# A change to a kernel

A Trainium2 kernel in Tile. Each change is traced through the code before it is run; then its result is given, and at the end why.

## The inputs

From the reference program:

~~~python
D_MODEL = 1024
BATCH = 1
SEQ = 256
DEPTH = 2
GRID_W = 64
CTX_LEN = 256
EPS = 1e-6
N_MOD = 9
D_FF = 2816
CONV_A_W = 256
CONV_A_K = 3
SGU_W = 256
SGU_GROUPS = 4
SGU_GROUP_W = SGU_W // SGU_GROUPS
CHUNK = 128
DA_HEADS = 4
DA_HEAD_DIM = 64
DA_W = DA_HEADS * 2 * DA_HEAD_DIM
ROPE_BASE = 10000.0
ROPE_NF = DA_HEAD_DIM // 4
Q_BLOCK = 128
CONF_W = 256
CONF_K = 31
N_BRANCH = 4
A_OFF = 0
B_OFF = A_OFF + 3 * CONV_A_W
Q_OFF = B_OFF + 2 * SGU_W
K_OFF = Q_OFF + DA_W
V_OFF = K_OFF + DA_W
D_OFF = V_OFF + DA_W
G_OFF = D_OFF + 2 * CONF_W
IN_COLS = G_OFF + N_BRANCH * D_MODEL
kernel_name = "hybrid_gated_mixers_dit_block"
_drawn_inputs = setup_inputs
def setup_inputs(seed: int = 0) -> dict:
    key = jax.random.key(seed)
    ks = iter(jax.random.split(key, 32))
    def nrm(shape, scale):
        return scale * jax.random.normal(next(ks), shape, jnp.float32)
    L, D = DEPTH, D_MODEL
    return {
        "x": nrm((BATCH, SEQ, D), 1.0),
        "c": nrm((BATCH, D), 1.0),
        "ctx": nrm((BATCH, CTX_LEN, D), 1.0),
        "c_ctx": nrm((D,), 1.0),
        "w_ada": nrm((L, D, N_MOD * D), 0.5 * D ** -0.5),
        "b_ada": nrm((L, N_MOD * D), 0.02),
        "norm_g": 1.0 + nrm((L, 3, D), 0.02),
        "ffn1_w1": nrm((L, D, D_FF), D ** -0.5),
        "ffn1_w3": nrm((L, D, D_FF), D ** -0.5),
        "ffn1_w2": nrm((L, D_FF, D), D_FF ** -0.5),
        "ffn2_w1": nrm((L, D, D_FF), D ** -0.5),
        "ffn2_w3": nrm((L, D, D_FF), D ** -0.5),
        "ffn2_w2": nrm((L, D_FF, D), D_FF ** -0.5),
        "w_in": nrm((L, D, IN_COLS), D ** -0.5),
        "conv_a_w": nrm((L, CONV_A_K, CONV_A_W), CONV_A_K ** -0.5),
        "w_a_out": nrm((L, CONV_A_W, D), CONV_A_W ** -0.5),
        "sgu_w": nrm((L, SGU_GROUPS, CHUNK, CHUNK), CHUNK ** -0.5),
        "sgu_b": nrm((L, SGU_GROUPS, CHUNK), 0.02),
        "w_b_out": nrm((L, SGU_W, D), SGU_W ** -0.5),
        "lam_p": nrm((L, 4, DA_HEAD_DIM), 0.1),
        "subln_g": 1.0 + nrm((L, 2 * DA_HEAD_DIM), 0.02),
        "w_c_out": nrm((L, DA_W, D), DA_W ** -0.5),
        "conf_dw": nrm((L, CONF_K, CONF_W), CONF_K ** -0.5),
        "conf_db": nrm((L, CONF_W), 0.02),
        "conf_ln_g": 1.0 + nrm((L, CONF_W), 0.02),
        "conf_ln_b": nrm((L, CONF_W), 0.02),
        "w_d_out": nrm((L, CONF_W, D), CONF_W ** -0.5),
        "w_o": nrm((L, D, D), D ** -0.5),
        "final_g": 1.0 + nrm((D,), 0.02),
    }
def setup_inputs(seed=0):
    import zlib
    import numpy as np
    out = dict(_drawn_inputs(seed))
    spreads = {}
    factors = {'norm_g': 4.042,
     'sgu_b': 41.232,
     'lam_p': 8.0,
     'subln_g': 64.0,
     'conf_db': 55.934,
     'conf_ln_g': 64.0,
     'conf_ln_b': 64.0,
     'final_g': 7.633}
    for name, (base, spread) in spreads.items():
        noise = np.random.default_rng([zlib.crc32(name.encode()), seed]).standard_normal(out[name].shape)
        drawn = base * np.exp(spread * noise) if base else spread * noise
        out[name] = jnp.asarray(drawn.astype(out[name].dtype))
    for name, factor in factors.items():
        out[name] = (out[name] * factor).astype(out[name].dtype)
    return out
~~~

## The kernel

This version passes the check below. Parts that the changes do not touch are left out, as marked.

~~~python
import itertools
from contextlib import ExitStack
import numpy as np
import concourse.bass as bass
import concourse.tile as tile
from concourse import mybir
from concourse._compat import with_exitstack
from concourse.masks import make_identity
F32 = mybir.dt.float32
F32R = mybir.dt.float32r
BF16 = mybir.dt.bfloat16
I32 = mybir.dt.int32
AF = mybir.ActivationFunctionType
ALU = mybir.AluOpType
PSUM = bass.MemoryType.PSUM
P = 128
D = 1024
KD = D // P
SEQ = 256
T = 2 * SEQ
DEPTH = 2
D_FF = 2816
KF = D_FF // P
CW = 256
CONF_K = 31
PAD = CONF_K // 2
HEADS = 4
EPS = 1e-6
NRAW, NW, NA = 6, 3, 36
NMM, NT2 = 3, 5
AHEAD, KEEP_LATE, ADA_LATE = 33, 200, 100
BACK, FRONT = 4, 3
JOIN = 2
HK = 3
DLAG = 2
LAG = 2
WARM = 20
LOADS = 3
ADA_FROM = 3
CONV = {1: 10, 2: 12}
SUBS = ((0, 8), (8, 16), (16, 22))
GC = float(np.sqrt(2.0 / np.pi))
LAM_INIT = [0.8 - 0.6 * float(np.exp(-0.3 * l)) for l in range(DEPTH)]
X_ = slice(0, SEQ)
C_ = slice(SEQ, T)
ALL = slice(0, T)
def f32(ap):
    return ap.bitcast(F32)
@with_exitstack
def backbone(ctx: ExitStack, tc: tile.TileContext, a: dict, out: bass.AP):
    nc = tc.nc
    pin = [False]
    class Engine:
        def __init__(self, e):
            self.e = e
        def __getattr__(self, name):
            f = getattr(self.e, name)
            if not pin[0]:
                return f
            def g(*x, **y):
                return tc.keep_in_program_order(f(*x, **y))
            return g
    V, S, G, PE, SP = (Engine(e) for e in (nc.vector, nc.scalar, nc.gpsimd, nc.tensor, nc.sync))
    cst = ctx.enter_context(tc.tile_pool(name="cst", bufs=1))
    act = ctx.enter_context(tc.tile_pool(name="act", bufs=1))
    wts = ctx.enter_context(tc.tile_pool(name="wts", bufs=1))
    tmp = ctx.enter_context(tc.tile_pool(name="tmp", bufs=1))
    sml = ctx.enter_context(tc.tile_pool(name="sml", bufs=1))
    psm = ctx.enter_context(tc.tile_pool(name="psm", bufs=NMM, space=PSUM))
    psx = ctx.enter_context(tc.tile_pool(name="psx", bufs=7 - NMM, space=PSUM))
    pst = ctx.enter_context(tc.tile_pool(name="pst", bufs=1, space=PSUM))
    n_ = [0]
    def nm(s):
        n_[0] += 1
        return f"{s}_{n_[0]}"
    def T2(dt=F32, tag="t2", bufs=NT2):
        return tmp.tile([P, T] if dt is not BF16 else [P, 2, T], dt, tag=tag, bufs=bufs, name=nm(tag))
    def A2(dt=F32R):
        return act.tile([P, T], dt, tag="a2", bufs=NA, name=nm("a2"))
    def HL(n):
        if 2 * n > T:
            return A2(), A2()
        t = A2()
        return t[:, :n], t[:, n:2 * n]
    def small(shape, dt=F32, tag="s", bufs=4):
        return sml.tile(shape, dt, tag=tag, bufs=bufs, name=nm(tag))
    def pmm():
        return psm.tile([P, T], F32, tag="mm", name=nm("mm"))
    def pax():
        return psx.tile([P, T], F32, tag="ax", name=nm("ax"))
    def pstat():
        return pst.tile([P, T], F32, tag="st", name=nm("st"))
    mhalf = cst.tile([P, 4], F32, name="mhalf")
    G.memset(mhalf, -0.5)
    s32 = cst.tile([P, KD, 32], F32, name="s32")
    G.memset(s32, 0.0)
    ident = cst.tile([P, P], F32, name="ident")
    make_identity(nc, ident)
    ones = cst.tile([P, 1], F32, name="ones")
    G.memset(ones, 1.0)
    cs = cst.tile([P, KD, 2], F32, name="cs")
    SP.dma_start(cs, a["cs"])
    XS = [act.tile([P, KD, SEQ], F32, tag=f"X{s}", bufs=1, name=f"X{s}") for s in range(2)]
    for s in range(2):
        for k in range(0, KD, KD // 2):
            SP.dma_start(XS[s][:, k:k + KD // 2, :], a["xT"][s][:, k:k + KD // 2, :])
    def X(m, c):
        return XS[c.start // SEQ][:, m, :]
    late = []
    def cload(name, shape, now=False):
        t = cst.tile(shape, F32, name=f"c_{name}")
        if now:
            G.dma_start(t, a[name])
        else:
            late.append((t, a[name]))
        return t
    b_ada = cload("b_ada", [P, DEPTH, 72, 2], True)
    norm_g = cload("norm_g", [P, DEPTH, 3, KD, 2], True)
    final_g = cload("final_g", [P, KD])
    rope = cload("rope", [P, 2, SEQ])
    conv_a = cload("conv_a", [P, DEPTH, 2, 3])
    conf_dw = cload("conf_dw", [P, DEPTH, 2, CONF_K])
    conf_v = cload("conf_v", [P, DEPTH, 3, 2])
    subln = cload("subln", [P, DEPTH])
    th = small([P, KD, 2], tag="sc")
    S.activation(th, cs, AF.Tanh, scale=0.5)
    V.tensor_scalar(th, th, 0.5, 0.5, ALU.mult, ALU.add)
    V.tensor_tensor(s32[:, :, 0:2], th, cs, ALU.mult)
    s_b = cst.tile([P, 2, D], F32, name="s_b")
    def late_loads():
        SP.dma_start(s_b, a["cs_b"])
        for t, src in late + list(zip(sgu_b, (a["sgu_b"][l] for l in range(DEPTH)))):
            SP.dma_start(t, src)
    def silu_b():
        for s in range(2):
            for o in range(0, D, T):
                th = T2()
                S.activation(th, s_b[:, s, o:o + T], AF.Tanh, scale=0.5)
                V.tensor_scalar(th, th, 0.5, 0.5, ALU.mult, ALU.add)
                V.tensor_tensor(s_b[:, s, o:o + T], th, s_b[:, s, o:o + T], ALU.mult)
    sgu_b = [cst.tile([P, 2, P], F32, name=f"sgub{l}") for l in range(DEPTH)]
    nlam = cst.tile([P, DEPTH], F32, name="nlam")
    sg = cst.tile([P, DEPTH], F32, name="sg")
    def constants():
        pin[0] = True
        lam_p = T2().rearrange("p (l i d) -> p l i d", l=DEPTH, i=4)
        G.dma_start(lam_p, a["lam_p"])
        lt = T2()[:, :DEPTH * 128].rearrange("p (l i d) -> p l i d", l=DEPTH, i=2)
        V.tensor_tensor(lt, lam_p[:, :, 0::2, :], lam_p[:, :, 1::2, :], ALU.mult)
        ls = small([P, DEPTH, 2], tag="ls", bufs=1)
        V.tensor_reduce(ls, lt, mybir.AxisListType.X, ALU.add)
        S.activation(ls, ls, AF.Exp)
        V.tensor_tensor(nlam, ls[:, :, 1], ls[:, :, 0], ALU.subtract)
        for l in range(DEPTH):
            V.tensor_scalar(nlam[:, l:l + 1], nlam[:, l:l + 1], -LAM_INIT[l], None, ALU.add)
            V.tensor_scalar(sg[:, l:l + 1], subln[:, l:l + 1], 1 - LAM_INIT[l], None, ALU.mult)
        pin[0] = False
    mods = [cst.tile([P, 72, 2], F32, name=f"mod{l}") for l in range(DEPTH)]
    nrm_a = [[cst.tile([P, KD, 2], F32, name=f"na{l}{i}") for i in range(3)] for l in range(DEPTH)]
    nrm_b = lambda l, i: mods[l][:, 3 * i * KD:(3 * i + 1) * KD, :]
    gate = [[cst.tile([P, KD, 2], F32, name=f"gt{l}{i}") for i in range(3)] for l in range(DEPTH)]
    def raw_load(src, n, ahead=AHEAD):
        r = wts.tile([P, 1024], F32, tag="raw", bufs=NRAW, name=nm("raw"))
        with tc.high_priority(offset=ahead):
            SP.dma_start(r[:, :n], src)
        return r
    class Weights(list):
        wide = 1024
    def split_to(hi, lo, r, o, n, prio=AHEAD, eng=None):
        with tc.high_priority(offset=prio):
            S.copy(hi[:, :n], r[:, o:o + n])
            step = T if eng is None else SEQ
            for q in range(0, n, step):
                e = min(n, q + step)
                (eng or V).tensor_tensor(lo[:, q:e], r[:, o + q:o + e], f32(hi[:, q:e]), ALU.subtract)
        return hi, lo
    def split(r, o, n, eng=None, prio=AHEAD):
        hi = wts.tile([P, 1024], F32R, tag="whi", bufs=NW, name=nm("whi"))
        lo = wts.tile([P, 1024], F32R, tag="wlo", bufs=NW, name=nm("wlo"))
        return Weights([split_to(hi, lo, r, o, n, prio, eng)])
    kept = {}
    def half_tiles(r, prio):
        w = Weights(split_to(A2(), A2(), r, x, T, prio) for x in range(0, 1024, T))
        w.wide = T
        return w
    def keep(key, src, n=2048):
        for o in range(0, n, 1024):
            r = raw_load(src[:, o:o + 1024], 1024)
            kept.setdefault(key, []).append(half_tiles(r, -KEEP_LATE))
    def pair(key, src, pinned=False):
        if key in kept:
            return kept[key]
        rs = [raw_load(src[:, o:o + 1024], 1024) for o in (0, 1024)]
        pin[0] = pinned
        ws = [split(r, 0, 1024) for r in rs]
        pin[0] = False
        return ws
    def mm3(ps, lhs, rhs, start, stop):
        (lh, ll), (rh, rl) = lhs, rhs
        PE.matmul(ps, lh, rh, start=start, stop=False)
        PE.matmul(ps, lh, rl, start=False, stop=False)
        PE.matmul(ps, ll, rh, start=False, stop=stop)
    def wk(w, k, n=P):
        i, o = divmod(k * n, w.wide)
        return tuple(x[:, o:o + n] for x in w[i])
    def cols(t, c):
        return t[0][:, c], t[1][:, c]
    def mods_ready(l, j, k):
        i, what = divmod(j, 3)
        v = mods[l][:, j * KD + k.start:j * KD + k.stop, :]
        if what == 1:
            V.scalar_tensor_tensor(nrm_a[l][i][:, k, :], v, 1.0, norm_g[:, l, i, k, :], ALU.add, ALU.mult)
        elif what == 2:
            V.tensor_scalar(gate[l][i][:, k, :], v, 1.0 if i == 1 else 0.25, None, ALU.mult)
    def ada_steps(l, js):
        for j in js:
            for k in range(KD):
                m = j * KD + k
                r = raw_load(a["w_ada"][l, m // 2][:, m % 2 * D:(m % 2 + 1) * D], D)
                with tc.high_priority(offset=-ADA_LATE):
                    for s in range(2):
                        junk = T2(BF16)
                        V.tensor_tensor_reduce(out=junk.rearrange("p a b -> p (a b)"),
                                               in0=r, in1=s_b[:, s, :], scale=1.0,
                                               scalar=0.0, op0=ALU.mult, op1=ALU.add,
                                               accum_out=mods[l][:, m, s:s + 1])
                yield
            v = mods[l][:, j * KD:(j + 1) * KD, :]
            V.tensor_tensor(v, v, b_ada[:, l, j * KD:(j + 1) * KD, :], ALU.add)
            mods_ready(l, j, slice(0, KD))
    def first_load(k):
        r = [A2(F32) for _ in range(4)]
        for x in range(4):
            SP.dma_start(r[x], a["w_ada0"][k][:, x * T:(x + 1) * T])
        return r, raw_load(a["ffn_a0"][k], 768, 0)
    def ada_first(k, r):
        ps = pax()
# ... lines 238 to 252 left out
        mods_ready(0, 1, slice(k, k + 1))
    def rsqrt(v, n):
        y = small([P, n], tag=f"ry{n}")
        G.tensor_tensor(y, v, mhalf[:, :n], ALU.pow)
        return y
    def bcast(ps, col):
        PE.matmul(ps, col.to_broadcast([P, P]), ident, start=True, stop=True)
    sq_acc = {}
    def square_in(m, c):
        key = c.start
        if key not in sq_acc:
            sq_acc[key] = tmp.tile([P, SEQ], F32, tag="ssq", bufs=2, name=nm("ssq"))
            S.activation(sq_acc[key], X(m, c), AF.Square)
            return
        sq = T2()
# ... lines 268 to 272 left out
    rms_out = []
    def rms(c, acc=None):
        if acc is None:
            acc = sq_acc.pop(c.start)
        nt = (c.stop - c.start) // P
        ps = pstat()
        for t in range(nt):
            PE.matmul(ps[:, t:t + 1], acc[:, t * P:(t + 1) * P], ones, start=True, stop=True)
        v = small([P, nt], tag="ms")
        V.tensor_scalar(v, ps[:, :nt], 1.0 / D, EPS, ALU.mult, ALU.add)
        y = rsqrt(v, nt)
        yield
        pb = pax()
        for t in range(nt):
            bcast(pb[:, t * P:(t + 1) * P], y[:, t:t + 1])
        rms_out.append(pb[:, :nt * P])
    def modulate(l, i, c, h, rb, k):
        s = c.start // SEQ
        t = T2()
        V.scalar_tensor_tensor(t[:, c], X(k, c), nrm_a[l][i][:, k, s:s + 1], rb, ALU.mult, ALU.mult)
        yield
        b = nrm_b(l, i)[:, k, s:s + 1]
        S.activation(h[k][0][:, c], t[:, c], AF.Identity, bias=b)
        V.scalar_tensor_tensor(h[k][1][:, c], t[:, c], b, f32(h[k][0][:, c]), ALU.add, ALU.subtract)
    def modulated(l, i, c, h):
        yield from rms(c)
        rb = rms_out.pop()
        for k in range(KD):
            for _ in modulate(l, i, c, h, rb, k):
                pass
            if k % HK == HK - 1:
                yield
    def h_tiles():
        return [tuple(act.tile([P, T], F32R, tag=f"h{x}", bufs=KD, name=nm("h" + x)) for x in "hl")
                for k in range(KD)]
    def residual(m, ps, l, i, c):
        for s in range(c.start // SEQ, c.stop // SEQ):
            xs = slice(s * SEQ, (s + 1) * SEQ)
            V.scalar_tensor_tensor(X(m, xs), ps[:, s * SEQ - c.start:(s + 1) * SEQ - c.start],
                                   gate[l][i][:, m, s:s + 1], X(m, xs), ALU.mult, ALU.add)
    def together(ws, h, cc):
        m = cc.stop - cc.start
        qs = [pmm() for _ in ws]
        for k in range(len(h)):
            for q, w in zip(qs, ws):
                mm3(q[:, :m], wk(w, k), cols(h[k], cc), k == 0, k == len(h) - 1)
        return qs
    def halves(c):
        return [slice(o, o + SEQ) for o in range(c.start, c.stop, SEQ)]
    pend = []
    def later(g):
        pend.append(g)
        return g
    def tick():
        for g in list(pend):
            try:
                next(g)
            except StopIteration:
                pend.remove(g)
    def settle(g):
        while g in pend:
            try:
                next(g)
            except StopIteration:
                pend.remove(g)
    def order(ms, c, front=0, back=0):
        if c.stop - c.start == SEQ:
            return [(m, c, True) for m in ms]
        x, y = halves(c)
        f, b = ms[:front], ms[len(ms) - back:]
        def apart(one):
            return [(m, x, True) for m in one] + [(m, y, m != one[-1]) for m in one[::-1]]
        return apart(f) + [(m, c, True) for m in ms[front:len(ms) - back]] + apart(b)
    class Norms:
        def __init__(self, l, i):
            self.l, self.i, self.h, self.g = l, i, None, {}
            self.left = {0: KD, SEQ: KD}
        def add(self, m, c):
            for hh in halves(c):
                square_in(m, hh)
                self.left[hh.start] -= 1
                if not self.left[hh.start]:
                    self.g[hh.start] = later(self.make(hh))
        def make(self, hh):
            self.h = self.h or h_tiles()
            return modulated(self.l, self.i, hh, self.h)
        def need(self, c):
            for hh in halves(c):
                if hh.start in self.g:
                    settle(self.g[hh.start])
            return self.h
    class Final(Norms):
        def __init__(self):
            self.h, self.g, self.left = None, {}, {0: KD}
            self.xg = [A2(F32).rearrange("p (k t) -> p k t", k=2) for _ in range(KD // 2)]
        def make(self, c):
            yield from rms(c)
            rb = rms_out.pop()
            for o in range(0, KD, 2):
                t = T2().rearrange("p (k t) -> p k t", k=2)
                V.tensor_tensor(t, self.xg[o // 2], rb.unsqueeze(1).to_broadcast([P, 2, SEQ]), ALU.mult)
                (SP if o % 4 else S).dma_start(out[:, o:o + 2, :], t)
        def add(self, m, c):
            super().add(m, c)
            S.mul(self.xg[m // 2][:, m % 2, :], X(m, c), final_g[:, m:m + 1])
    def swiglu(ps, g, cc):
        m = cc.stop - cc.start
        t = T2()
        S.activation(t[:, :m], ps[0][:, :m], AF.Tanh, scale=0.5)
        u = T2()
        V.scalar_tensor_tensor(u[:, :m], t[:, :m], 1.0, ps[0][:, :m], ALU.add, ALU.mult)
        V.tensor_tensor(u[:, :m], u[:, :m], ps[1][:, :m], ALU.mult)
        S.copy(g[0][:, cc], u[:, :m])
        V.tensor_tensor(g[1][:, cc], u[:, :m], f32(g[0][:, cc]), ALU.subtract)
    def ffn(l, f, src, c, nxt, ada=(), first=None, ahead=()):
        i = 2 * f
        pre = {}
        ada = iter(ada)
        for lo_j, hi_j in SUBS:
            g = {}
            js = list(range(lo_j, hi_j))
            if lo_j == 0 and first is not None:
                g = first()
                js = js[len(g):]
            g.update({j: HL(c.stop - c.start) for j in js})
            for j, cc, fresh in order(js, c, front=FRONT if lo_j == 0 and first is None else 0):
                h = src.need(cc)
                if c == X_ and lo_j == j == 0:
                    pre[2] = pair(None, a["ffn_a"][l, f, 2], True)
                if fresh:
                    w = pre.pop(j) if j in pre else pair(("ffn", j), a["ffn_a"][l, f, j])
                m = cc.stop - cc.start
                if lo_j == 0 and j < 2:
                    ps = together(w, h, cc)
                else:
                    ps = []
                    for y in range(2):
                        ps += together(w[y:y + 1], h, cc)
                        if first is not None or j >= ADA_FROM or lo_j:
                            next(ada, None)
                swiglu(ps, g[j], cc)
                if kept and cc.stop == c.stop and j == (0 if c == ALL else 1):
                    kept.clear()
                tick()
                if hi_j == KF and j >= hi_j - len(ahead):
                    ahead[j - hi_j]()
            nk = hi_j - lo_j
            last = hi_j == KF
            ws = {}
            qs = {}
            for n, (m, cc, fresh) in enumerate(order(list(range(KD)), c, back=BACK if last else 0)):
                for x in (range(JOIN) if n == 0 else (m,) if n >= JOIN and fresh else ()):
                    r = raw_load(a["ffn_b"][l, f, x][:, lo_j * P:hi_j * P], nk * P)
                    ws[x] = split(r, 0, nk * P)
                if n == 0:
                    qs = dict(enumerate(together([ws[x] for x in range(JOIN)], [g[lo_j + k] for k in range(nk)], cc)))
                q = qs.pop(m) if m in qs else together([ws[m]], [g[lo_j + k] for k in range(nk)], cc)[0]
                residual(m, q, l, i, cc)
                if last:
                    nxt.add(m, cc)
                else:
                    next(ada, None)
                tick()
        for _ in ada:
            pass
    def to_hl(src, n=T):
        hi, lo = HL(n)
        S.copy(hi[:, :n], src)
        V.tensor_tensor(lo[:, :n], src, f32(hi[:, :n]), ALU.subtract)
        return hi, lo
    def mix(l, nrm, c, nxt, ahead=()):
        n = c.stop - c.start
        ns = n // SEQ
        nt = n // P
        halves_c = halves(c)
        h = nrm.need(X_)
        W = SEQ + 2 * PAD
        def v3(x):
            return x[:, :n].rearrange("p (s t) -> p s t", t=SEQ)
        def feat(w, cc=c):
            return together([w], nrm.need(cc), cc)[0]
        def half(src, i):
            r = raw_load(src[:, 1024 * i:1024 * (i + 1)], 1024)
            return split(r, 0, 1024)
        cos, sin = rope[:, 0, :], rope[:, 1, :]
        swap = list(range(16, 32)) + list(range(16))
        def rotary(f, ps):
            S.copy(f, ps)
            rot = T2()
            V.stream_shuffle(rot[:, X_], f, swap)
            V.tensor_tensor(rot[:, X_], rot[:, X_], sin, ALU.mult)
            G.tensor_tensor(f, f, cos, ALU.mult)
            V.tensor_tensor(f, rot[:, X_], f, ALU.add)
        class Head:
            def __init__(self, hd):
                self.hd = hd
                self.q = HL(n)
                self.k = (A2(), A2())
                self.of = A2(F32)
            def put(self, dst, ps, cc):
                if cc.start == 0:
                    f = T2()
                    rotary(f[:, X_], ps[:, X_])
                    self.parts(dst, f[:, X_], X_)
                if cc.stop == T:
                    self.parts(dst, ps[:, C_.start - cc.start:C_.stop - cc.start], C_)
            def parts(self, dst, f, cc):
                S.copy(dst[0][:, cc], f)
                V.tensor_tensor(dst[1][:, cc], f, f32(dst[0][:, cc]), ALU.subtract)
            def put_q(self, ps, cc):
                self.put(self.q, ps, cc)
            def put_k(self, ps, cc):
                self.put(self.k, ps, cc)
        heads = {}
        def qk_fill(hd):
            src = a["w_qk"][l, hd]
            w = pair(None, src)
            heads[hd] = H = Head(hd)
            H.put_q(feat(w[0]), c)
            yield
            H.put_k(feat(w[1], ALL), ALL)
            yield
# ... lines 495 to 525 left out
        on = [None] * HEADS
# ... lines 527 to 589 left out
        def gelu2(dst, ps, m):
            s1 = T2()
            S.activation(s1[:, :m], ps, AF.Square)
            V.scalar_tensor_tensor(s1[:, :m], s1[:, :m], 1 / 0.044715, ps, ALU.add, ALU.mult)
            S.activation(s1[:, :m], s1[:, :m], AF.Tanh, scale=0.044715 * GC)
            V.scalar_tensor_tensor(dst, s1[:, :m], 1.0, ps, ALU.add, ALU.mult)
        def ln_stats(z, mv, t2):
            for t in range(2):
                st = small([P, 6], tag="bn")
                V.bn_stats(st, z[:, t * 256:(t + 1) * 256])
                V.bn_aggr(mv[:, 2 * t2 + t, :], st)
        def ln_apply(zs, mv, eps):
            vr = small([P, nt], tag="ms")
            V.tensor_scalar(vr, mv[:, :, 1], eps, None, ALU.add)
            rs = rsqrt(vr, nt)
            for t in range(nt):
                zz = zs[t // 2][:, (t % 2) * 256:(t % 2 + 1) * 256]
                V.tensor_scalar(zz, zz, mv[:, t, 0:1], rs[:, t:t + 1], ALU.subtract, ALU.mult)
        vn, u2, yb = [], [], []
# ... lines 609 to 629 left out
        def u_fill():
            w = pair(None, a["w_bu"][l])
            for ct in range(2):
                q = feat(w[ct])
                u2.append(A2(F32))
                gelu2(u2[ct][:, :n], q[:, :n], n)
                yield
        def spatial():
            ws = ws_[0]
            sb = sgu_b[l]
            for ct in range(2):
                sf = T2()
                for t2 in range(nt // 2):
                    ps = pax()
                    for t in range(2):
                        mm3(ps[:, t * 256:(t + 1) * 256],
                            cols(vn[t2], slice(t * 256 + ct * P, t * 256 + (ct + 1) * P)),
                            wk(ws, ct, 256), True, True)
                    for g in range(2):
                        rows = slice(64 * g, 64 * g + 64)
                        src = ps[rows].rearrange("p (t x) -> p t x", t=2)[:, :, g * P:(g + 1) * P]
                        dst = sf[rows, t2 * 256:(t2 + 1) * 256].rearrange("p (t x) -> p t x", t=2)
                        V.tensor_tensor(dst, src, sb[rows, ct:ct + 1, :].to_broadcast([64, 2, P]), ALU.add)
                V.scalar_tensor_tensor(sf[:, :n], sf[:, :n], 0.5, u2[ct][:, :n], ALU.mult, ALU.mult)
                yb.append(to_hl(sf[:, :n], n))
                yield
# ... lines 656 to 661 left out
        accs, yd = [], []
        def padded():
            pd = tmp.tile([P, 2, W], F32, tag="pad", bufs=2, name=nm("pad"))
            G.memset(pd, 0.0)
            return pd
        def d_fill():
            for ct in range(2):
                w = pair(None, a["w_d"][l, ct])
                pa = feat(w[0])
                yield
                pb = feat(w[1])
                t = T2()
                S.activation(t[:, :n], pb[:, :n], AF.Tanh, scale=0.5)
                pd = padded()
                V.scalar_tensor_tensor(pd[:, :ns, PAD:PAD + SEQ], v3(t), 1.0, v3(pa), ALU.add, ALU.mult)
                accs.append(A2(F32))
                taps.append(taps_of(pd, v3(accs[ct]), ct))
                yield
        taps, done = [], []
        def taps_of(pd, acc, ct):
            for j in range(CONF_K):
                src = pd[:, :ns, j:j + SEQ]
                if j == 0:
                    V.tensor_scalar(acc, src, dwh[:, ct, 0:1], conf_v[:, l, 0, ct:ct + 1], ALU.mult, ALU.add)
                else:
                    V.scalar_tensor_tensor(acc, src, dwh[:, ct, j:j + 1], acc, ALU.mult, ALU.add)
                yield
        def convolve(m):
            for _ in range(m):
                while taps and next(taps[0], taps) is taps:
                    taps.pop(0)
        def conf_norm():
            mv = small([P, nt, 2], tag="mv", bufs=2)
            zts = []
            for t2 in range(nt // 2):
                pt = pax()
                for t in range(2):
                    for ct in range(2):
                        tt = 2 * t2 + t
                        PE.transpose(pt[:, t * 256 + ct * P:t * 256 + (ct + 1) * P],
                                     accs[ct][:, tt * P:(tt + 1) * P], ident)
                z = A2(F32)
                S.copy(z, pt)
                ln_stats(z, mv, t2)
                zts.append(z)
            ln_apply(zts, mv, EPS)
            yield
            for ct in range(2):
                pt = pax()
                for tt in range(nt):
                    PE.transpose(pt[:, tt * P:(tt + 1) * P],
                                 zts[tt // 2][:, (tt % 2) * 256 + ct * P:(tt % 2) * 256 + (ct + 1) * P], ident)
                t = T2()
                S.activation(t[:, :n], pt[:, :n], AF.Tanh, bias=gb[:, 1, ct:ct + 1], scale=gb[:, 0, ct:ct + 1])
                y = T2()
                S.activation(y[:, :n], pt[:, :n], AF.Identity, bias=gb[:, 1, ct:ct + 1], scale=gb[:, 0, ct:ct + 1])
                V.scalar_tensor_tensor(y[:, :n], t[:, :n], 1.0, y[:, :n], ALU.add, ALU.mult)
                yd.append(to_hl(y[:, :n], n))
                yield
        ya = []
        def a_fill():
            for ct in range(2):
                w = pair(None, a["w_a"][l, ct])
                pc = feat(w[0])
                cg = T2()
                S.copy(cg[:, :n], pc[:, :n])
                yield
                px = feat(w[1])
                pd = padded()
                V.tensor_tensor(pd[:, :ns, 1:1 + SEQ], v3(cg), v3(px), ALU.mult)
                acc = A2(F32)
                av = v3(acc)
                V.tensor_scalar(av, pd[:, :ns, 0:SEQ], conv_a[:, l, ct, 0:1], None, ALU.mult)
                for j in (1, 2):
                    V.scalar_tensor_tensor(av, pd[:, :ns, j:j + SEQ], conv_a[:, l, ct, j:j + 1], av,
                                           ALU.mult, ALU.add)
                yield
                pg = feat(half(a["w_a"][l, 2], ct))
                V.tensor_tensor(acc[:, :n], acc[:, :n], pg[:, :n], ALU.mult)
                ya.append(to_hl(acc[:, :n], n))
                yield
        begin()
        others = itertools.chain(v_fill(), u_fill(), a_fill())
        per = 1 if ns == 2 else 2
        for hd in range(HEADS):
            H = heads[hd]
            fill = qk_fill(hd + 1) if hd < HEADS - 1 else iter(())
            for s in range(ns):
                at = [(A2(), A2()) for _ in range(2 if s == 0 else 1)]
                es = small([P, 2], tag="es", bufs=6)
                for qt in range(2):
                    later(unit(H, s, qt, at, es))
                    tick()
                    for _ in range(per):
                        if next(fill, fill) is fill:
                            next(others, None)
        for _ in others:
            tick()
        later(spatial())
        for _ in d_fill():
            tick()
        def gate_of(w):
            q = feat(w)
            t = A2(F32)
            S.activation(t[:, :n], q[:, :n], AF.Tanh, scale=0.5)
            tick()
            return t
        def gated(w, kk, ys, t, tot):
            q = pax()
            for k, y in enumerate(ys):
                mm3(q[:, :n], wk(w, kk + k), cols(y, slice(0, n)), k == 0, k == len(ys) - 1)
            V.scalar_tensor_tensor(t[:, :n], t[:, :n], 1.0, q[:, :n], ALU.add, ALU.mult)
            if tot is not None:
                V.tensor_tensor(t[:, :n], t[:, :n], tot[:, :n], ALU.add)
            return t
        tots = []
        for m in range(KD):
            w = pair(None, a["w_g"][l, m][:, 0:2048])
            ts = [gate_of(w[0]), gate_of(w[1])]
            convolve(CONV[ns])
            ts.append(gate_of(half(a["w_g"][l, m], 2)))
            if m == 0:
                while len(pend):
                    tick()
            w = half(a["w_out"][l, m], 0)
            tot = None
            for b, ys in enumerate((ya, yb, on)):
                tot = gated(w, 2 * b, ys, ts[b], tot)
            tots.append(tot)
            if not taps and not done:
                done.append(later(conf_norm()))
        convolve(2 * CONF_K)
        if not done:
            done.append(later(conf_norm()))
        merged = []
        ts = []
        ahead = list(ahead)
        dos = []
        for m in range(KD + DLAG):
            if ns == 1 and m in (1, 3):
                dos.append(half_tiles(raw_load(a["w_do"][l, len(dos)], 1024), AHEAD))
            if m < KD:
                ts.append(gate_of(half(a["w_g"][l, m], 3)))
            if m == DLAG - 1:
                settle(done[0])
            m -= DLAG
            if m < 0:
# ... lines 809 to 820 left out
        ws = {}
# ... lines 822 to 833 left out
    def pair_of(k, c):
        return XS[c.start // SEQ][:, k:k + 2, :].rearrange("p k t -> p (k t)")
    def root(st):
        v = small([P, 2], tag="ms")
        V.tensor_scalar(v, st[:, :2], 1.0 / D, EPS, ALU.mult, ALU.add)
        return rsqrt(v, 2)
    def first():
# ... lines 841 to 843 left out
        for _ in range(WARM):
            PE.matmul(warm[:, :P], ident, ident, start=True, stop=True)
        ys = []
# ... lines 847 to 866 left out
        for y, c in zip(ys, (X_, C_)):
            for t in range(2):
                bcast(pb[:, c.start + t * P:c.start + (t + 1) * P], y[:, t:t + 1])
        rb = [pb[:, c] for c in (X_, C_)]
        ps = [pmm() for _ in range(3)] + [pax() for _ in range(2)] + [pstat()]
        def ready(k):
            parts = [modulate(0, 0, c, n0.h, rb[c.start // SEQ], k) for c in (X_, C_)]
            for g in parts:
                next(g)
            w = split(loads[k][1], 0, 768, G)
            for g in parts:
                next(g, None)
            return w
        w = ready(0)
        for k in range(KD):
            if k + LOADS < KD:
                loads.append(first_load(k + LOADS))
            elif k + LOADS == KD:
                late_loads()
            steps = [lambda j=j: mm3(ps[j], wk(w, j), n0.h[k], k == 0, k == KD - 1) for j in range(6)]
            if k < KD - 1:
                ada = ada_first(k + 1, loads[k + 1][0])
                steps.insert(0, lambda: next(ada))
                steps.insert(2 if k else 3, lambda: next(ada, None))
            for f in steps:
                f()
            if k < KD - 1:
                w = ready(k + 1)
        pin[0] = False
        g = {j: (A2(), A2()) for j in range(3)}
        for j in range(3):
            swiglu(ps[2 * j:2 * j + 2], g[j], ALL)
        silu_b()
        constants()
        return g
    def for_ffn(l, f):
        return [lambda j=j: keep(("ffn", j), a["ffn_a"][l, f, j]) for j in range(2)]
    def for_mix(l):
        return [lambda: keep("qk", a["w_qk"][l, 0])] + [
            lambda b=b: keep(("v", b), a["w_v"][l][:, 2048 * b:2048 * (b + 1)]) for b in range(2)]
    n1, n2 = Norms(0, 1), Norms(0, 2)
    ffn(0, 0, n0, ALL, n1, ada_steps(0, range(2, 9)), first, for_mix(0))
    mix(0, n1, ALL, n2, for_ffn(0, 1))
    n3 = Norms(1, 0)
    ffn(0, 1, n2, ALL, n3, ada_steps(1, range(6)), None, for_ffn(1, 0))
    n4 = Norms(1, 1)
    ffn(1, 0, n3, ALL, n4, ada_steps(1, range(6, 9)), None, for_mix(1))
    n5 = Norms(1, 2)
    mix(1, n4, X_, n5, for_ffn(1, 1))
    fin = Final()
    ffn(1, 1, n5, X_, fin)
    fin.need(X_)
def _layout(i):
    f = lambda x: np.ascontiguousarray(x, dtype=np.float32)
    L = DEPTH
    g = {}
    cat = np.concatenate([i["x"][0], i["ctx"][0]], axis=0)
    g["xT"] = f(cat.T.reshape(KD, P, 2, SEQ).transpose(2, 1, 0, 3))
    g["cs"] = f(np.stack([i["c"][0], i["c_ctx"]], -1).reshape(KD, P, 2).transpose(1, 0, 2))
    def kp(w, n):
        *b, K, M = w.shape
        w = w.reshape(*b, K // P, P, M // n, n)
        nb = len(b)
        w = np.moveaxis(w, (nb + 2, nb + 1), (nb, nb + 1))
        return w.reshape(*b, M // n, P, K // P * n)
    g["cs_b"] = f(np.broadcast_to(np.stack([i["c"][0], i["c_ctx"]]), (P, 2, D)))
    wa = i["w_ada"].reshape(L, KD, P, 9216)
    g["w_ada0"] = f(wa[0, ..., :2048].reshape(KD, P, 2, KD, P).transpose(3, 1, 0, 2, 4).reshape(KD, P, 2048))
    g["w_ada"] = f(i["w_ada"].transpose(0, 2, 1).reshape(L, 36, 2, P, D).transpose(0, 1, 3, 2, 4).reshape(L, 36, P, 2 * D))
    twice = lambda x: np.repeat(x[..., None], 2, axis=-1)
    g["b_ada"] = f(twice(i["b_ada"].reshape(L, 72, P).transpose(2, 0, 1)))
    g["norm_g"] = f(twice(i["norm_g"].reshape(L, 3, KD, P).transpose(3, 0, 1, 2)))
    g["final_g"] = f(i["final_g"].reshape(KD, P).T)
    g["ffn_a"] = f(np.stack([np.concatenate([kp(i[f"ffn{k}_w1"], P), kp(i[f"ffn{k}_w3"], P)], -1)
                             for k in (1, 2)], 1))
    g["ffn_a0"] = f(np.stack([i["ffn1_w1"][0, :, :384].reshape(KD, P, 3, P),
                              i["ffn1_w3"][0, :, :384].reshape(KD, P, 3, P)], 3).reshape(KD, P, 768))
    g["ffn_b"] = f(np.stack([kp(i[f"ffn{k}_w2"], P) for k in (1, 2)], 1))
    w = i["w_in"]
    t = kp(w, P)
    two = lambda x, y: np.concatenate([t[:, x], t[:, y]], -1)
    g["w_a"] = f(np.stack([two(2, 4), two(3, 5), two(0, 1)], 1))
    g["w_bu"] = f(two(6, 7))
    g["w_bv"] = f(kp(w[..., 1024:1280], 256)[:, 0])
    g["w_qk"] = f(np.stack([two(10 + j, 14 + j) for j in range(HEADS)], 1))
    g["w_v"] = f(kp(w[..., 2304:2816], 512)[:, 0])
    g["w_d"] = f(np.stack([two(22, 24), two(23, 25)], 1))
    g["w_g"] = f(np.concatenate([t[:, 26 + 8 * b:34 + 8 * b] for b in range(4)], -1))
    g["w_out"] = f(np.concatenate([kp(i[n], P) for n in ("w_a_out", "w_b_out", "w_c_out")], -1))
    d = kp(i["w_d_out"], P)
    g["w_do"] = f(np.concatenate([d[:, x::4] for x in range(4)], -1))
    g["w_o"] = f(kp(i["w_o"], P))
    g["sgu_wT"] = f(i["sgu_w"].transpose(0, 3, 1, 2).reshape(L, P, 512))
    g["sgu_b"] = f(np.repeat(i["sgu_b"].reshape(L, 2, 2, 1, P), 64, axis=3).reshape(L, 2, P, P).transpose(0, 2, 1, 3))
    g["conv_a"] = f(i["conv_a_w"].reshape(L, 3, 2, P).transpose(3, 0, 2, 1))
    g["conf_dw"] = f(i["conf_dw"].reshape(L, CONF_K, 2, P).transpose(3, 0, 2, 1))
    g["conf_v"] = f(np.stack([i["conf_db"], i["conf_ln_g"], i["conf_ln_b"]], 1).reshape(L, 3, 2, P).transpose(3, 0, 1, 2))
    g["subln"] = f(i["subln_g"].T)
    g["lam_p"] = f(np.broadcast_to(i["lam_p"], (P, L, 4, 64)))
    tok = np.arange(SEQ)
    inv = (10000.0 ** (-np.arange(16, dtype=np.float32) / np.float32(16))).astype(np.float32)
    d = np.arange(P) % 64
    pos = np.where((d // 32 == 0)[:, None], (tok // 64)[None], (tok % 64)[None]).astype(np.float32)
    ang = (pos * inv[d % 16][:, None]).astype(np.float32)
    sign = np.where((d % 32) // 16 == 0, -1.0, 1.0).astype(np.float32)[:, None]
    g["rope"] = f(np.stack([np.cos(ang), np.sin(ang) * sign], 1))
    return g
def kernel(**inputs):
    import concourse.bacc as bacc
    from concourse.bass_utils import run_bass_kernel_spmd
    nc = bacc.Bacc("TRN2", target_bir_lowering=False, num_devices=1)
    arrays = _layout({k: np.asarray(v) for k, v in inputs.items()})
    aps = {k: nc.dram_tensor(f"in_{k}", v.shape, F32, kind="ExternalInput").ap() for k, v in arrays.items()}
    out = nc.dram_tensor("out_xT", (P, KD, SEQ), F32, kind="ExternalOutput").ap()
    with tile.TileContext(nc) as tc:
        backbone(tc, aps, out)
    r = run_bass_kernel_spmd(nc, [{f"in_{k}": v for k, v in arrays.items()}], core_ids=[0])
    o = r.results[0]["out_xT"].reshape(P, KD, SEQ)
    return np.ascontiguousarray(o.transpose(2, 1, 0)).reshape(1, SEQ, D)
~~~

## The check

Each version is built for the chip and then run in the instruction-level simulator with its race detector on. The run must end, and the outputs must be finite and agree with the reference within bounds. A version can fail by a data race, a semaphore race, a deadlock, NaN or inf, wrong values, a read of memory that it has not written, or a refusal by the build. The simulator fills memory that was never written with NaN and refuses most reads of bytes that still belong to an earlier tile. Tile gives a tile its slot at its first write; tiles of one tag take their slots in the order in which the code first writes them, while other ready work may be reordered; a deadlock over slots is found when the kernel is built.

## Change 1, to the kernel above

~~~diff
--- before.py
+++ after.py
@@ -116,7 +116,6 @@
         return t
     b_ada = cload("b_ada", [P, DEPTH, 72, 2], True)
     norm_g = cload("norm_g", [P, DEPTH, 3, KD, 2], True)
-    final_g = cload("final_g", [P, KD])
     rope = cload("rope", [P, 2, SEQ])
     conv_a = cload("conv_a", [P, DEPTH, 2, 3])
     conf_dw = cload("conf_dw", [P, DEPTH, 2, CONF_K])
@@ -361,20 +360,6 @@
                 if hh.start in self.g:
                     settle(self.g[hh.start])
             return self.h
-    class Final(Norms):
-        def __init__(self):
-            self.h, self.g, self.left = None, {}, {0: KD}
-            self.xg = [A2(F32).rearrange("p (k t) -> p k t", k=2) for _ in range(KD // 2)]
-        def make(self, c):
-            yield from rms(c)
-            rb = rms_out.pop()
-            for o in range(0, KD, 2):
-                t = T2().rearrange("p (k t) -> p k t", k=2)
-                V.tensor_tensor(t, self.xg[o // 2], rb.unsqueeze(1).to_broadcast([P, 2, SEQ]), ALU.mult)
-                (SP if o % 4 else S).dma_start(out[:, o:o + 2, :], t)
-        def add(self, m, c):
-            super().add(m, c)
-            S.mul(self.xg[m // 2][:, m % 2, :], X(m, c), final_g[:, m:m + 1])
     def swiglu(ps, g, cc):
         m = cc.stop - cc.start
         t = T2()
@@ -440,6 +425,119 @@
         S.copy(hi[:, :n], src)
         V.tensor_tensor(lo[:, :n], src, f32(hi[:, :n]), ALU.subtract)
         return hi, lo
+    halfs = (slice(0, T), slice(T, D))
+    def tok(t):
+        return slice(t * P, (t + 1) * P)
+    def part(x, o, n=P):
+        return tuple(y[:, o:o + n] for y in x)
+    def columns(src, i, n=2):
+        return split(raw_load(src[:, 1024 * i:1024 * i + n * T], n * T), 0, n * T)
+    def sweep(src, lhs, evac, nk=KD, held=4):
+        ps = [pmm(), pmm()]
+        n = nk // 2
+        def one(w, i, t):
+            for k in (2 * i, 2 * i + 1):
+                mm3(ps[t], lhs(k, t), wk(w, k % 2, T), k == 0, k == nk - 1)
+        for i in range(n - held):
+            w = columns(src, i)
+            for t in range(2):
+                one(w, i, t)
+        ws = [columns(src, i) for i in range(n - held, n)]
+        for t in range(2):
+            for i, w in zip(range(n - held, n), ws):
+                one(w, i, t)
+            evac(t, ps[t])
+            tick()
+    def spread(cols_):
+        o = [A2(F32), A2(F32)]
+        for hf in range(2):
+            q = pax()
+            for k in range(4):
+                bcast(q[:, k * P:(k + 1) * P], cols_[:, 4 * hf + k, 0:1])
+            S.copy(o[hf], q)
+        return o
+    class Rows:
+        def __init__(self):
+            self.x = XS[1].rearrange("p k t -> p (k t)").rearrange("p (t f) -> p t f", t=2)
+            self.ss = [[small([P, 1], tag="ss", bufs=8) for _ in range(2)] for _ in range(2)]
+        def turn(self):
+            for t in range(2):
+                for hf in range(2):
+                    q = pax()
+                    for k in range(4):
+                        PE.transpose(q[:, k * P:(k + 1) * P], XS[0][:, 4 * hf + k, tok(t)], ident)
+                    S.copy(self.x[:, t, halfs[hf]], q)
+                    yield
+        def add(self, t, hf, ps, g):
+            u = T2()
+            V.tensor_tensor(u, ps, g[hf], ALU.mult)
+            x = self.x[:, t, halfs[hf]]
+            V.tensor_tensor(x, x, u, ALU.add)
+            sq = T2()
+            S.activation(sq, x, AF.Square, accum_out=self.ss[t][hf])
+            if hf == 0:
+                V.tensor_scalar(self.ss[t][0], self.ss[t][0], D * EPS, None, ALU.add)
+        def root(self, t):
+            v = small([P, 1], tag="ms1")
+            V.tensor_scalar(v, self.ss[t][1], self.ss[t][0], 1.0 / D, ALU.add, ALU.mult)
+            return rsqrt(v, 1)
+    def renorm(rows, t, l, i, h):
+        y = rows.root(t)
+        xs = []
+        for hf in range(2):
+            xs.append(A2(F32))
+            V.tensor_scalar(xs[hf], rows.x[:, t, halfs[hf]], y, None, ALU.mult)
+        yield
+        for hf in range(2):
+            q = pax()
+            for k in range(4):
+                PE.transpose(q[:, k * P:(k + 1) * P], xs[hf][:, k * P:(k + 1) * P], ident)
+            u = T2()
+            hi, lo = h[t][hf]
+            for k in range(4):
+                c = slice(k * P, (k + 1) * P)
+                m, b = nrm_a[l][i][:, 4 * hf + k, 0:1], nrm_b(l, i)[:, 4 * hf + k, 0:1]
+                S.activation(hi[:, c], q[:, c], AF.Identity, bias=b, scale=m)
+                V.tensor_scalar(u[:, c], q[:, c], m, b, ALU.mult, ALU.add)
+            V.tensor_tensor(lo, u, f32(hi), ALU.subtract)
+    def ffn_rows(rows, h, g2, fg, fin):
+        g = []
+        def hidden(us):
+            q = pax()
+            for j in range(2):
+                for t in range(2):
+                    PE.transpose(q[:, j * SEQ + t * P:j * SEQ + (t + 1) * P], us[t][:, j * P:(j + 1) * P], ident)
+            g.append((A2(), A2()))
+            hi, lo = g[-1]
+            S.copy(hi, q)
+            V.tensor_tensor(lo, q, f32(hi), ALU.subtract)
+            yield
+        def late_hidden(us):
+            yield
+            yield from hidden(us)
+        def lhs(k, t):
+            return part(h[t][k // 4], k % 4 * P)
+        for j in range(KF // 2):
+            us = []
+            def evac(t, ps):
+                e = T2()
+                S.activation(e[:, :SEQ], ps[:, :SEQ], AF.Tanh, scale=0.5)
+                u = T2()
+                V.scalar_tensor_tensor(u[:, :SEQ], e[:, :SEQ], 1.0, ps[:, :SEQ], ALU.add, ALU.mult)
+                V.tensor_tensor(u[:, :SEQ], u[:, :SEQ], ps[:, SEQ:], ALU.mult)
+                us.append(u)
+                if t:
+                    later(late_hidden(us))
+            sweep(a["ffn_r"][j], lhs, evac)
+        while pend:
+            tick()
+        def ghs(k, t):
+            return part(g[k // 2], k % 2 * SEQ + t * P)
+        for hf in range(2):
+            def evac(t, ps, hf=hf):
+                rows.add(t, hf, ps, g2)
+                fin(t, hf)
+            sweep(a["ffn_s"][hf], ghs, evac, KF)
     def mix(l, nrm, c, nxt, ahead=()):
         n = c.stop - c.start
         ns = n // SEQ
@@ -760,6 +858,77 @@
         later(spatial())
         for _ in d_fill():
             tick()
+        def rows_end(rows):
+            def lhs(k, t):
+                return cols(h[k], tok(t))
+            def outs(w, ys, t, gt, tot):
+                q = pax()
+                for k, y in enumerate(ys):
+                    mm3(q, cols(y, tok(t)), wk(w, k, T), k == 0, k == len(ys) - 1)
+                V.scalar_tensor_tensor(gt, gt, 1.0, q, ALU.add, ALU.mult)
+                if tot is not None:
+                    V.tensor_tensor(gt, gt, tot, ALU.add)
+                return gt
+            def gates(b, hf):
+                gt = [A2(F32), A2(F32)]
+                sweep(a["w_gr"][2 * b + hf], lhs,
+                      lambda t, ps: S.activation(gt[t], ps, AF.Tanh, scale=0.5))
+                return gt
+            turn = rows.turn()
+            tots = []
+            for hf in range(2):
+                tot = [None, None]
+                for b in range(3):
+                    gt = gates(b, hf)
+                    convolve(CONV[1])
+                    if hf == b == 0:
+                        while len(pend):
+                            tick()
+                    ys = (ya, yb, on)[b]
+                    src = a["w_outr"][hf, b]
+                    w = Weights(columns(src, i)[0] for i in range(len(ys) // 2))
+                    tot = [outs(w, ys, t, gt[t], tot[t]) for t in range(2)]
+                    next(turn, None)
+                tots.append(tot)
+            convolve(2 * CONF_K)
+            done = later(conf_norm())
+            g3 = [gates(3, hf) for hf in range(2)]
+            settle(done)
+            merged = {}
+            g1 = spread(gate[l][1])
+            rows.h = h2 = [[tuple(act.tile([P, T], F32R, tag=f"h{x}", bufs=KD, name=nm("h" + x)) for x in "hl")
+                            for _ in range(2)] for _ in range(2)]
+            def merge(hf):
+                for m in range(4 * hf, 4 * hf + 4, 2):
+                    q = pax()
+                    for x in range(2):
+                        for t in range(2):
+                            PE.transpose(q[:, x * SEQ + t * P:x * SEQ + (t + 1) * P],
+                                         tots[hf][t][:, (m % 4 + x) * P:(m % 4 + x + 1) * P], ident)
+                    hi, lo = A2(), A2()
+                    S.activation(hi, q, AF.Copy, scale=0.5)
+                    V.scalar_tensor_tensor(lo, q, 0.5, f32(hi), ALU.mult, ALU.subtract)
+                    for x in range(2):
+                        merged[m + x] = part((hi, lo), x * SEQ, SEQ)
+            for hf in range(2):
+                w = columns(a["w_dor"][hf], 0)
+                for t in range(2):
+                    tots[hf][t] = outs(w, yd, t, g3[hf][t], tots[hf][t])
+            for hf in range(2):
+                merge(hf)
+            def mhs(k, t):
+                return part(merged[k], t * P)
+            def evac(hf):
+                def f(t, ps):
+                    rows.add(t, hf, ps, g1)
+                    if hf:
+                        later(renorm(rows, t, 1, 2, h2))
+                return f
+            sweep(a["w_or"][0], mhs, evac(0), held=0)
+            sweep(a["w_or"][1], mhs, evac(1))
+        if ns == 1:
+            rows_end(nxt)
+            return
         def gate_of(w):
             q = feat(w)
             t = A2(F32)
@@ -911,11 +1080,25 @@
     ffn(0, 1, n2, ALL, n3, ada_steps(1, range(6)), None, for_ffn(1, 0))
     n4 = Norms(1, 1)
     ffn(1, 0, n3, ALL, n4, ada_steps(1, range(6, 9)), None, for_mix(1))
-    n5 = Norms(1, 2)
-    mix(1, n4, X_, n5, for_ffn(1, 1))
-    fin = Final()
-    ffn(1, 1, n5, X_, fin)
-    fin.need(X_)
+    rows = Rows()
+    mix(1, n4, X_, rows)
+    g2 = spread(gate[1][2])
+    fg = [A2(F32), A2(F32)]
+    for hf in range(2):
+        SP.dma_start(fg[hf], a["final_r"][:, halfs[hf]])
+    xg = [A2(F32), A2(F32)]
+    def fin(t, hf):
+        x = rows.x[:, t, halfs[hf]]
+        if hf == 0:
+            G.tensor_tensor(xg[t], x, fg[0], ALU.mult)
+            return
+        y = rows.root(t)
+        o = [A2(F32), A2(F32)]
+        V.scalar_tensor_tensor(o[1], x, y, fg[1], ALU.mult, ALU.mult)
+        SP.dma_start(out[t][:, halfs[1]], o[1])
+        S.mul(o[0], xg[t], y)
+        S.dma_start(out[t][:, halfs[0]], o[0])
+    ffn_rows(rows, rows.h, g2, fg, fin)
 def _layout(i):
     f = lambda x: np.ascontiguousarray(x, dtype=np.float32)
     L = DEPTH
@@ -936,7 +1119,7 @@
     twice = lambda x: np.repeat(x[..., None], 2, axis=-1)
     g["b_ada"] = f(twice(i["b_ada"].reshape(L, 72, P).transpose(2, 0, 1)))
     g["norm_g"] = f(twice(i["norm_g"].reshape(L, 3, KD, P).transpose(3, 0, 1, 2)))
-    g["final_g"] = f(i["final_g"].reshape(KD, P).T)
+    g["final_r"] = f(np.broadcast_to(i["final_g"], (P, D)))
     g["ffn_a"] = f(np.stack([np.concatenate([kp(i[f"ffn{k}_w1"], P), kp(i[f"ffn{k}_w3"], P)], -1)
                              for k in (1, 2)], 1))
     g["ffn_a0"] = f(np.stack([i["ffn1_w1"][0, :, :384].reshape(KD, P, 3, P),
@@ -956,6 +1139,14 @@
     d = kp(i["w_d_out"], P)
     g["w_do"] = f(np.concatenate([d[:, x::4] for x in range(4)], -1))
     g["w_o"] = f(kp(i["w_o"], P))
+    g["w_gr"] = f(kp(w[1, :, 3328:], T))
+    g["w_outr"] = f(np.stack([np.pad(kp(i[n][1], T), ((0, 0), (0, 0), (0, 2048 - i[n].shape[1] * 4)))
+                              for n in ("w_a_out", "w_b_out", "w_c_out")], 1))
+    g["w_dor"] = f(kp(i["w_d_out"][1], T))
+    g["w_or"] = f(kp(i["w_o"][1], T))
+    g["ffn_r"] = f(np.concatenate([kp(i[f"ffn2_{n}"][1], SEQ).reshape(KF // 2, P, KD, SEQ) for n in ("w1", "w3")], -1)
+                   .reshape(KF // 2, P, KD * T))
+    g["ffn_s"] = f(kp(i["ffn2_w2"][1], T))
     g["sgu_wT"] = f(i["sgu_w"].transpose(0, 3, 1, 2).reshape(L, P, 512))
     g["sgu_b"] = f(np.repeat(i["sgu_b"].reshape(L, 2, 2, 1, P), 64, axis=3).reshape(L, 2, P, P).transpose(0, 2, 1, 3))
     g["conv_a"] = f(i["conv_a_w"].reshape(L, 3, 2, P).transpose(3, 0, 2, 1))
@@ -977,9 +1168,8 @@
     nc = bacc.Bacc("TRN2", target_bir_lowering=False, num_devices=1)
     arrays = _layout({k: np.asarray(v) for k, v in inputs.items()})
     aps = {k: nc.dram_tensor(f"in_{k}", v.shape, F32, kind="ExternalInput").ap() for k, v in arrays.items()}
-    out = nc.dram_tensor("out_xT", (P, KD, SEQ), F32, kind="ExternalOutput").ap()
+    out = nc.dram_tensor("out_x", (2, P, D), F32, kind="ExternalOutput").ap()
     with tile.TileContext(nc) as tc:
         backbone(tc, aps, out)
     r = run_bass_kernel_spmd(nc, [{f"in_{k}": v for k, v in arrays.items()}], core_ids=[0])
-    o = r.results[0]["out_xT"].reshape(P, KD, SEQ)
-    return np.ascontiguousarray(o.transpose(2, 1, 0)).reshape(1, SEQ, D)
+    return np.ascontiguousarray(r.results[0]["out_x"]).reshape(1, SEQ, D)
~~~

### Trace

**Step 1. The diff in order.**
- `final_g` cload and class `Final` go. `a["final_r"]` replaces them, loaded into two `a2` tiles.
- New helpers are `tok`, `part`, `columns`, `sweep` and `spread`. They touch tags `raw`, `whi`/`wlo`, `mm`, `ax` and `a2`.
- `Rows` reuses `XS[1]` as `[P, 2, 1024]` token-major, with small tags `ss` (8) and `ms1` (4).
- `renorm` uses `a2`, `ax`, `t2` and the new `h2` tiles, tags `hh`/`hl`.
- `ffn_rows` makes eleven `g` pairs in `a2`, with `t2` for the hidden rows.
- `rows_end` in `mix` replaces the tail when `ns == 1`.
- The driver replaces the last FFN. `_layout` gains six arrays, and the output becomes `(2, P, D)`.
- `NRAW, NW, NA = 6, 3, 36` and `NT2 = 5` are untouched.

**Step 2. Do the new host layouts match their readers?**
`kp(w[1, :, 3328:], T)` gives 4096 columns as `(8, 128, 4096)`, and `a["w_gr"][2 * b + hf]` indexes 0 to 7. In `w_outr`, the 256-row weights make 1024 columns plus 1024 of padding and the 512-row one makes 2048, stacked as `(2, 3, 128, 2048)`. `columns(src, i)` reads 1024 wide, and `wk(w, k % 2, T)` gives offsets 0 and 512. For `ffn_r`, `(11, P, 8, 256)` twice concatenates to 512 per k: w1 is in the first 256 columns, w3 in the rest, as `evac` reads them. `ffn_s` is `(2, 128, 22 * 512)`. All agree.

**Step 3. Is the arithmetic still the same?**
`spread` uses `bcast`, whose result at `[m, n]` is the column's value at n, so gates lie along the free dim. `gate[1][2]` holds 0.25, matching the doubled silu and the half residual. The root is `(ss1 + ss0 + D*EPS) / D` to the power -0.5. `merge` scales the doubled gate sum by 0.5. No wrong value is visible.

**Step 4. Is `XS[1]` free when `turn` writes it?**
Layer 1's ctx stream has no residual after `ffn(1, 0)`, and its norms are consumed by `nrm.need`. `turn` has four pieces, and `next(turn, None)` is called six times before the first `rows.add`. All of `rows.x` is therefore written first.

**Step 5. Do `a2` and PSUM tiles suffice?**
In `ffn_rows`, `g` takes 22, `fg` 2, `g2` 2, `xg` 2, and `o` up to 4 over both t: 32 of 36. In `rows_end` the large set is `tots` 4, `g3` 4, `yd` 2, `g1` 2 and merged 8. `h2` needs four of eight slots per tag, and old `h` has its last reads in `gates(3, hf)`. A sweep takes two of three `mm` tiles, each one bank, with `start` only at k = 0.

**Step 6. `sweep` holds how many weights?**
With `nk=KD`, n = 4 and `held=4`, so `range(0)` is empty and `ws = [columns(src, i) for i in range(n - held, n)]` makes four splits, w0 to w3. Tag `whi` has `bufs=NW`, 3, and so has `wlo`. Slots go to w0, w1 and w2. The first write of w3 needs w0 released. The last reader of w0 is `one(w0, 0, 1)`, which the code places after `one(w3, 3, 0)`. Does that alone close a cycle?

The t = 1 matmuls write `ps[1]` and the t = 0 ones `ps[0]`. They share no data, and ready work may be reordered. In `gates`, `lhs` for t = 1 reads old `h`, complete already. PE can run t = 1 on w0, w1 and w2 early, release w0, split w3 and finish both. The visible ticked work there (`spatial`, `conf_norm`) uses `ax`, not `mm`, so it does not stand before `ps[1]` in that tag. `unit` is not printed and is not judged. So four held on three slots survives only where t = 1 operands do not depend on t = 0 finishing.

**Step 7. The last `w_or` sweep.**
`sweep(a["w_or"][1], mhs, evac(1))` reads `merged`, complete for both t, so the escape of step 6 holds. The ticks:
- t = 0: `later(renorm(rows, 0, ...))`, and the tick runs its first part, up to `yield`.
- t = 1: `later(renorm(rows, 1, ...))`. The tick finishes renorm 0, writing `h2[0]`, and runs only the first part of renorm 1.

`h2[1]` is not yet written. `rows_end` returns, and `spread(gate[1][2])` and the loads of `fg` do not tick.

**Step 8. `ffn_rows`, j = 0, by hand.**
Code order:
1. w0 to w3 are loaded and split.
2. t = 0 matmuls read `h[0]` with w0, w1, w2, w3 into `ps[0]`.
3. `evac(0)`: `e = T2()` is written by `S.activation(e[:, :SEQ], ps[:, :SEQ], AF.Tanh, ...)`, then `u`.
4. `tick()` runs the second part of renorm 1: transposes, `u = T2()`, `hi`, then `V.tensor_tensor(lo, u, f32(hi), ALU.subtract)`.
5. t = 1 matmuls read `h[1]` with w0 to w3.

In code order each read follows its write, so this is no unwritten read. What about slots?

**Step 9. Following the chain.**
- Split w3 waits for one of w0, w1 and w2 to be released.
- Each of these is read by a t = 1 matmul, and `mm3` also reads `ll`, the `lo` half of `h[1]`.
- `lo` of `h[1]` needs renorm 1's `u`, a `t2` tile.
- `t2` tiles are first written in code order, and that `u` comes after `e` of `evac(0)`.
- `e` reads `ps[0]`, complete only after t = 0's matmuls with k = 6, 7, which use w3.
- w3 waits for its slot.

The cycle is closed. Could a free `t2` slot break it? No: the order of first writes binds even with slots free. Could PE reorder out of it? Only t = 1 with w0 could help, and it is the blocked one. The raw tiles (four of six) do not matter. `high_priority` on the splits changes rank, not slot availability. Three slots against four weights makes this independent of timing.

**Step 10. Remaining places, briefly.**
For j ≥ 1, both `h` rows exist. `late_hidden` keeps two `u` tiles over the next `e` and `u`, four of five. The `ffn_s` sweep holds four of eleven column sets, but `g` is complete after `while pend: tick()`, so it has the escape of step 6. Output DMAs write disjoint `out[t][:, halfs[...]]`. GpSimd's new multiply has SBUF operands only, which is legal since it cannot access PSUM, as the Trainium skill's PSUM page says. SBUF growth is small: `ss` and `ms1` tiles, less `final_g`.

**Step 11. Weighing.**
No race, bad shape or wrong value was found in the printed lines. The one fault is the slot cycle at the first sweep of `ffn_rows`: `whi`/`wlo` with three slots, four held, joined to the `t2` order through renorm 1. It holds on every schedule and should be met while the kernel is being built, ahead of any run. The forecast is a deadlock.

Verdict before the run: it deadlocks (chance of passing: 7 in 100).

### Result

The version deadlocked.

~~~text
DeadlockException: Deadlock detected!
Tile whi_3221_16505 (needed by I-16507, InstTensorCopy from kernel.py::170) is waiting for a slot of tag 'whi' of pool 'wts' (bufs=3); all of that tag's slots are held by whi_3212_16484, whi_3215_16491, whi_3218_16498.
Tile raw_3257_16704 (needed by I-16705, InstDMACopy from kernel.py::164) is waiting for a slot of tag 'raw' of pool 'wts' (bufs=6); all of that tag's slots are held by raw_3220_16503, raw_3233_16600, raw_3236_16607, raw_3239_16614, raw_3242_16621, raw_3254_16697.
If the tiles on a line above must be live at the same time, raise bufs= for their tag or give some of them another tag.
  line 1172, in kernel: with tile.TileContext(nc) as tc:
~~~

## Trying a fix

Step 9 found it: `whi_3221` is w3 of the first `ffn_rows` sweep, and the three holders `whi_3212`, `whi_3215` and `whi_3218` are w0 to w2. The repair must finish renorm 1 before that sweep; `held=3` would read `h[1]` unwritten.

~~~diff
--- before.py
+++ after.py
@@ -503,4 +503,6 @@
     def ffn_rows(rows, h, g2, fg, fin):
         g = []
+        while pend:
+            tick()
         def hidden(us):
             q = pax()
~~~

Both rows of `h2` and renorm 1's two `t2` tiles now precede `e` of the first sweep, so t = 1 matmuls can release w0 without waiting for w3. No tile is added; `t2` stays within five and `a2` at about 32 of 36. The remaining risk is a fault in the last FFN or its output that the deadlock hid, such as wrong values or a cycle in the `ffn_s` sweep. A pass is likely. Chance of passing: 82 in 100.

The patched version passed the check.

The run confirms that draining `pend` before the first `ffn_rows` sweep removes the deadlock and that the rest passes; the patched version was not run on a chip. The patch cures the cycle and keeps `held=4`. It gives up the place of renorm 1's second part between the t = 0 and t = 1 matmuls. Draining at the end of `rows_end` would be another place, untested. The sentence before the run that the repair "must finish renorm 1 before that sweep" is too strong. A tag of its own for `u` in `renorm` would also cut the `t2` leg, and a fourth slot for `whi` and `wlo`, if SBUF has the room, would let w3 be split; neither was tried.

## Why change 1 failed

The rule comes from the statement of the check: tiles of one tag are first written in code order, even when a slot is free. The message shows the full tags; the `t2` leg is read from code. Before the change, `ffn(1, 1, n5, X_, fin)` called `src.need(cc)`, which settled the norms before any matmul read `h`.

On a chip. The build stops while the instructions are being ordered, so no program exists and nothing reaches a chip.

The trace in hindsight. The forecast was right. Step 9 decided it: it joined the three `whi` slots to the order of `t2` first writes through renorm 1.

The second line of the message shows all six `raw` slots held: `raw_3220` of j = 0, four of j = 1 and one of j = 2. Step 9's "four of six" counts what j = 0 asks for, and it stands. Each of the six is read by a split that is w3's or comes after it in tag `whi`, so that line is a consequence.

Steps 1 and 10 leave out the small tag `ry1`, which `rsqrt(v, 1)` also uses; the tiles are one column wide, so step 10's finding that the growth is small stands.

The patched version's pass settles step 6's doubt: the `w_gr` and `w_or` sweeps still hold what they held, and so do the later `ffn_r` sweeps. It also bears out step 10's escape for the `ffn_s` sweep, which the first run left open. Step 6 left `unit` unjudged, since its lines are not printed.

To carry over. When code holds more tiles of one tag than the tag has slots, follow each holder's last reader back through its operands, both by data and by the order of first writes in their tags. If every holder's release leads back to the tile that waits, no slot comes free; if one release does not, the order can still work.
